# A change to a kernel

A Trainium2 kernel in raw Bass. Each change is traced through the code before it is run; then its result is given, and at the end why.

## The inputs

From the reference program:

~~~python
D_MODEL = 1024
BATCH = 1
SEQ = 512
DEPTH = 2
WINDOWS = (128, 512, 2048)
DILATIONS = (1, 4, 16)
N_GROUPS = 3
HEADS_PER_GROUP = 8
HEAD_DIM = 128
N_ATTN_HEADS = N_GROUPS * HEADS_PER_GROUP
ATTN_OUT_WIDTH = HEADS_PER_GROUP * HEAD_DIM
QKV_WIDTH = N_GROUPS * 3 * HEADS_PER_GROUP * HEAD_DIM
NUM_BUCKETS = 32
MAX_DISTANCE = 2048
LRU_WIDTH = D_MODEL
LRU_BLOCKS = 4
LRU_BLOCK_WIDTH = LRU_WIDTH // LRU_BLOCKS
LRU_CONV_WIDTH = 4
LRU_C = 8.0
D_FF = 3 * D_MODEL
FFN_CONV_WIDTH = 3
RMS_EPS = 1e-6
NEG_INF = -1e30
N_ATTN_LAYERS = (DEPTH + 1) // 2
N_LRU_LAYERS = DEPTH // 2
HEAD_DIM_2 = 64
Q_BLOCK = 128
ROPE_THETA = 10000.0
EPS = 1e-6
NSA_HEADS = 8
NSA_KV_GROUPS = 2
NSA_CMP_LEN = 32
NSA_CMP_STRIDE = 16
NSA_CMP_HIDDEN = 128
NSA_SEL_LEN = 64
NSA_SEL_TOPK = 16
NSA_WINDOW = 512
FORCE_SCORE = 1e9
NSA_WIDTH = NSA_HEADS * HEAD_DIM_2
NSA_KV_WIDTH = NSA_KV_GROUPS * HEAD_DIM_2
FOX_HEADS = 8
FOX_WIDTH = FOX_HEADS * HEAD_DIM_2
MEM_LEN = 256
MEM_HEADS = 4
N_BRANCH = 3
def setup_inputs(seed=0):
    out = dict(first_inputs(seed))
    for name, value in second_inputs(seed + 1).items():
        if name != "x":
            out[name + "_2"] = value
    return out
def setup_inputs(seed=0):
    import zlib
    import numpy as np
    out = dict(_drawn_inputs(seed))
    spreads = {}
    factors = {'lru_ga_b': 8.0,
     'lru_gx_b': 8.0,
     'mem_2': 2.729,
     'norm_g_2': 6.051,
     'mem_norm_g_2': 8.0,
     'nsa_q_norm_2': 8.0,
     'nsa_k_norm_2': 8.0,
     'cmp_pe_k_2': 8.0,
     'cmp_w1_k_2': 3.739,
     'cmp_w2_k_2': 3.663,
     'cmp_pe_v_2': 8.0,
     'fox_q_norm_2': 8.0,
     'fox_k_norm_2': 8.0,
     'mem_q_norm_2': 8.0,
     'mem_k_norm_2': 8.0}
    for name, (base, spread) in spreads.items():
        noise = np.random.default_rng([zlib.crc32(name.encode()), seed]).standard_normal(out[name].shape)
        drawn = base * np.exp(spread * noise) if base else spread * noise
        out[name] = __import__('jax').numpy.asarray(drawn.astype(out[name].dtype))
    for name, factor in factors.items():
        out[name] = (out[name] * factor).astype(out[name].dtype)
    return out
~~~

## The kernel

This version passes the check below. Parts that the changes do not touch are left out, as marked.

~~~python
from contextlib import ExitStack
import numpy as np
import concourse.bass as bass
from concourse import mybir
F32 = mybir.dt.float32
F32R = mybir.dt.float32r
BF16 = mybir.dt.bfloat16
I32 = mybir.dt.int32
ACT = mybir.ActivationFunctionType
ALU = mybir.AluOpType
AX_X = mybir.AxisListType.X
P = 128
T = 512
D = 1024
DC = D // P
TT = T // P
FC = 3 * D // P
NEG = -1.0e30
SLOTS = 3
EPS = 1e-6
HEADS = 8
GROUPS = 3
DIL = 4
BIAS_W = T + 2 * P
HD = 64
M = 256
MT = M // P
CMP_L, CMP_S = 32, 16
NC = T // CMP_S - 1
LAYER_COLS = 2 * DC + 9 + 2 * CMP_L + P + HD
C_NORM, C_MEMNORM, C_GAINS, C_PE, C_W2 = 0, DC, 2 * DC, 2 * DC + 9, 2 * DC + 9 + 2 * CMP_L
G_NSA_Q, G_CMP_K, G_SEL_K, G_WIN_K, G_FOX_Q, G_FOX_K, G_MEM_Q, G_MEM_K, G_FOX_BIAS = range(9)
K_COS, K_SIN, K_ROT, K_MASK, K_CMASK, K_HALF, K_SEL, K_PART = 0, T, 2 * T, 2 * T + P, 2 * T + 2 * P, 2 * T + 3 * P, 2 * T + 3 * P + 2, 2 * T + 3 * P + 10
CONST_COLS = K_PART + 3
F_ROW = 64
N_COLS = 8 * 8
class Signal:
    def __init__(self, sem):
        self.sem, self.n, self.value, self.counted, self.engine = sem, 0, {}, False, None
    def on(self, instruction, key=None, by=1):
        instruction.then_inc(self.sem, by)
        if not self.counted:
            assert self.engine in (None, instruction.name), "events of one semaphore come from one engine"
            self.engine = instruction.name
        self.n += by
        self.value[key] = self.n
        return self.sem, self.n
    def __getitem__(self, key):
        return self.sem, self.value[key] if self.counted else 1
class Signals:
    def __init__(self, nc, ctx):
        self.every = []
        def new(name):
            self.every.append(Signal(ctx.enter_context(nc.semaphore(name))))
            return self.every[-1]
        self.unit_loaded = [new(f"unit_loaded_{s}") for s in range(SLOTS)]
        self.gains_loaded, self.ident_loaded = new("gains_loaded"), new("ident_loaded")
        self.x_loaded = [new(f"x_loaded_{k}") for k in range(DC // 2)]
        self.lru_loaded, self.taps_loaded = new("lru_cols_loaded"), new("taps_loaded")
        self.bias_loaded = [new(f"bias_loaded_{s}") for s in range(2)]
        self.consts_loaded = new("consts_loaded")
        self.w1_loaded, self.mem_loaded = new("cmp_w1_loaded"), new("mem_loaded")
        self.out_stored = new("out_stored")
        self.unit_hi, self.unit_split = new("unit_hi_done"), new("unit_split")
        self.unit_multiplied = new("unit_multiplied")
        self.tokens_summed, self.factor_spread = new("tokens_summed"), new("factor_spread")
        self.logits_ready, self.turned = new("logits_ready"), new("turned")
        self.weighted, self.rows_turned = new("values_weighted"), new("rows_turned")
        self.rotated, self.compressed = new("rotated"), new("compressed")
        self.hi_done, self.squared = new("hi_done"), new("squared")
        self.wide_ready, self.bank_copied = new("factor_wide_ready"), new("bank_copied")
        self.exponentials, self.turned_out = new("exponentials_done"), new("turned_copied_out")
        self.rows_out, self.act_step = new("rows_copied_out"), new("function_applied")
        self.forget_biased = new("forget_biased")
        self.ones_set = new("ones_set")
        self.lo_done, self.factor_found = new("lo_done"), new("factor_found")
        self.evicted, self.residual_added = new("bank_evicted"), new("residual_added")
        self.squares_added, self.dve_step = new("squares_added"), new("vector_step_done")
        self.biased, self.maximum, self.normalized = new("logits_biased"), new("maximum_found"), new("rows_normalized")
        self.stored, self.roped = new("output_stored"), new("roped")
        self.prepared, self.gate_rows, self.short_turned_out = new("layer_prepared"), new("gate_rows_ready"), new("short_turned_copied_out")
class Counting:
    def __init__(self, name):
        self.name = name
    def op(self, *args, **kw):
        return self
    matmul = activation = dma_start = op
    tensor_tensor = scalar_tensor_tensor = tensor_scalar = tensor_copy = op
    tensor_tensor_scan = reduce_max = reciprocal = memset = op
    wait_ge = then_inc = op
class Area:
    def __init__(self, nc, at):
        self.nc, self.at = nc, at
    def take(self, name, shape, dt=F32):
        t = self.nc.alloc_sbuf_tensor_at(name, shape, dt, offset=self.at)
        size = 1
        for n in shape[1:]:
            size *= n
        self.at += -(-size * (2 if dt == BF16 else 4) // 32) * 32
        return t
class Factor:
    def __init__(self, area, name, n_tiles=TT, heads=False):
        self.by_token = area.take(f"{name}_by_token", [P, TT])
        self.wide = area.take(f"{name}_wide", [P, n_tiles * P])
        if heads:
            self.by_head = area.take(f"{name}_by_head", [P, 2 * TT])
            self.by_square = {h: area.take(f"{name}_square{h}", [P, h * TT]) for h in (1, 2)}
        self.tmp = [area.take(f"{name}_tmp{j}", [P, TT]) for j in range(2)]
class Norm:
    def __init__(self, name, src, gain, hi, lo, sq, r, n_tiles=TT, banks=(7, 6), heads=False):
        self.name, self.src, self.gain, self.hi, self.lo, self.sq, self.r = name, src, gain, hi, lo, sq, r
        self.n_tiles, self.n, self.banks, self.heads = n_tiles, n_tiles * P, banks, heads
        self.wide = r.wide[:, 0:n_tiles * P]
    def head_factor(self, heads):
        r, w = self.r, self.n_tiles * heads
        return (r.by_token if heads == 1 else r.by_head)[:, 0:w], r.by_square[heads][:, 0:w]
class Core:
    def __init__(self, nc, ctx, t):
        self.nc, self.t, self.s = nc, t, Signals(nc, ctx)
        self.bank = [ctx.enter_context(nc.psum_tensor(f"bank{b}", [P, T], F32)) for b in range(8)]
        a = Area(nc, 1152)
        self.w_raw = [a.take(f"w_raw{s}", [P, D]) for s in range(SLOTS)]
        self.w_hi = [a.take(f"w_hi{s}", [P, D], F32R) for s in range(SLOTS)]
        self.w_lo = [a.take(f"w_lo{s}", [P, D], F32R) for s in range(SLOTS)]
        self.x = a.take("x_res", [P, DC, T])
        self.narrow = [a.take(f"narrow{j}", [P, 8]) for j in range(3)]
        self.ident, self.ones = a.take("ident", [P, P]), a.take("ones", [P, P])
        self.gains = a.take("gains", [P, N_COLS])
        self.lru, self.taps = a.take("lru_cols", [P, 72]), a.take("taps", [P, 16 * FC])
        self.block_one(a.at)
        self.block_two(a.at)
        self.u = 0
    def block_one(self, at):
        a = Area(self.nc, at)
        self.rate = a.take("log_a_rate", [P, DC])
        self.hi, self.lo = a.take("in_hi", [P, DC, T], F32R), a.take("in_lo", [P, DC, T], F32R)
        self.y, self.acc = a.take("out_y", [P, DC, T]), a.take("out_squares", [P, T])
        self.sq = [a.take(f"square{j}", [P, T]) for j in range(2)]
        self.r = Factor(a, "factor")
        stage = a.at
        a = Area(self.nc, stage)
        self.oh, self.ol = a.take("attn_o_hi", [P, DC, T], F32R), a.take("attn_o_lo", [P, DC, T], F32R)
        self.decay = [a.take(f"decay_work{j}", [P, DC]) for j in range(4)]
        self.q = [[a.take(f"q{s}{g}", [P, DIL, P]) for g in range(GROUPS)] for s in range(2)]
        self.k = [[a.take(f"k{s}{g}", [P, DIL, P]) for g in range(GROUPS)] for s in range(2)]
        self.v = [[a.take(f"v{s}{g}", [P, TT, P]) for g in range(GROUPS)] for s in range(2)]
        self.vt = [a.take(f"vt{g}", [P, DIL, P]) for g in range(GROUPS)]
        self.bias = [a.take(f"bias{s}", [P, DIL * T + 2 * P]) for s in range(2)]
        self.logit = [a.take(f"logit{s}", [P, BIAS_W]) for s in range(2)]
        self.pt = [a.take(f"pt{s}", [P, BIAS_W]) for s in range(2)]
        self.stat = [a.take(f"stat{s}", [P, 4]) for s in range(2)]
        a = Area(self.nc, stage)
        self.hid_hi, self.hid_lo = a.take("ffn_hidden_hi", [P, FC, T], F32R), a.take("ffn_hidden_lo", [P, FC, T], F32R)
        self.cg = [a.take(f"ffn_g{j}", [P, T]) for j in range(2)]
        self.cv = [a.take(f"ffn_v{j}", [P, T]) for j in range(2)]
        self.raw = [a.take(f"ffn_raw{j}", [P, T]) for j in range(2)]
        a = Area(self.nc, stage)
        self.xb = a.take("xb", [P, DC, T])
        self.sh, self.sl = a.take("split_hi", [P, DC, T], F32R), a.take("split_lo", [P, DC, T], F32R)
        self.ga, self.gx, self.th = (a.take(n, [P, DC, T]) for n in ("gate_a", "gate_x", "tanh_sqrt_h"))
        self.lru_t = [a.take(f"lru_t{j}", [P, T]) for j in range(2)]
        self.lru_raw = [a.take(f"lru_raw{j}", [P, T]) for j in range(2)]
    def block_two(self, at):
        right = Area(self.nc, 220608)
        self.maskb, self.identb = right.take("mask_bf", [P, 2 * P], BF16), right.take("ident_bf", [P, P], BF16)
        self.cols = right.take("both_layers_cols", [P, 2, LAYER_COLS])
        self.kk = right.take("consts", [P, CONST_COLS])
        a = Area(self.nc, at)
        a.at += -(-LAYER_COLS * 4 // 32) * 32
        self.zh, self.zl = a.take("z_hi", [P, DC, T], F32R), a.take("z_lo", [P, DC, T], F32R)
        self.zr = Factor(a, "z_factor", heads=True)
        self.o_all = a.take("o_all", [P, 12, T])
        flat = self.o_all[:, :, :].rearrange("p a b -> p (a b)")
        self.w1 = flat[:, 0:CMP_L * P]
        self.xw = flat[:, CMP_L * P:CMP_L * (P + 2 * NC)].rearrange("p (l n) -> p l n", l=CMP_L)
        inner = a.at
        self.nsa_q, self.mem_q = a.take("nsa_q", [P, 4, T]), a.take("mem_q", [P, 4, T])
        self.sel_k, self.win_k = a.take("sel_k", [P, T]), a.take("win_k", [P, T])
        self.sel_v, self.win_v = a.take("sel_v", [P, TT, P]), a.take("win_v", [P, TT, P])
        self.mem_k, self.mem_v = a.take("mem_k", [P, 4, M]), a.take("mem_v", [P, MT, T])
        self.cmp_k, self.cmp_v = a.take("cmp_k", [P, NC]), a.take("cmp_v", [NC, P])
        self.gate = a.take("gate_rows", [P, TT, 32])
        self.fox_base, self.fox_rhs = a.take("fox_base", [P, T], BF16), a.take("fox_rhs", [P, T], BF16)
        work = a.at
        self.ep_sq = [a.take(f"ep_sq{j}", [P, T]) for j in range(2)]
        self.ep_vt = [a.take(f"ep_vt{j}", [P, T]) for j in range(2)]
        self.ep_rope = [a.take(f"ep_rope{j}", [P, T]) for j in range(2)]
        self.ep_nar = [[a.take(f"ep_nar{s}{j}", [P, 2 * TT]) for j in range(3)] for s in range(2)]
        self.ep_wide = [a.take(f"ep_wide{j}", [P, T]) for j in range(2)]
        self.kc = [a.take(n, [P, T]) for n in ("cmp_src_k", "cmp_src_v")]
        self.gs, self.fr = a.take("gate_cols", [P, T]), a.take("forget", [P, T])
        self.fw = [a.take(f"forget_work{j}", [P, T]) for j in range(3)]
        self.mem_sq = [a.take(f"mem_square{j}", [P, M]) for j in range(2)]
        self.mem_r = Factor(a, "mem_factor", MT, heads=True)
        self.hid = a.take("cmp_hidden", [P, 2 * NC])
        self.parts = [a.take(f"fox_part{j}", [P, T], BF16) for j in range(3)]
        self.cmp_sq = a.take("cmp_squares", [P, NC])
        self.cmp_nar = [a.take(f"cmp_nar{j}", [NC, 2]) for j in range(3)]
        self.cmp_wide = a.take("cmp_wide", [NC, P])
        a = Area(self.nc, 196032)
        self.ml, self.mh, self.mem = a.take("mem_lo", [P, DC, M], F32R), a.take("mem_hi", [P, DC, M], F32R), a.take("mem_in", [P, DC, M])
        a = Area(self.nc, 196032)
        self.fox_v, self.fox_k, self.fox_q = (a.take(n, [P, 4, T]) for n in ("fox_v", "fox_k", "fox_q"))
        a = Area(self.nc, work)
        self.at_p = [a.take(f"at_p{j}", [P, T]) for j in range(3)]
        self.at_pt = [a.take(f"at_pt{j}", [P, T]) for j in range(3)]
        self.at_st = [a.take(f"at_st{j}", [P, 6]) for j in range(6)]
        self.nq = [a.take(f"nsa_q_half{j}", [P, T]) for j in range(2)]
        self.fq = [a.take(f"fox_q_half{j}", [P, T]) for j in range(2)]
        self.fb = [a.take(f"fox_base_head{j}", [P, T], BF16) for j in range(2)]
        self.o_rows = [a.take(f"o_rows{j}", [P, TT, P]) for j in range(3)]
        a = Area(self.nc, inner)
        self.zoh, self.zol = a.take("oz_hi", [P, 12, T], F32R), a.take("oz_lo", [P, 12, T], F32R)
        late = a.at
        self.silu = [a.take(f"silu{j}", [P, T]) for j in range(3)]
        a = Area(self.nc, late)
        self.uh, self.ul = a.take("u_hi", [P, DC, T], F32R), a.take("u_lo", [P, DC, T], F32R)
    def gain(self, kind, layer):
        k = (kind * 2 + layer) * DC
        return self.gains[:, k:k + DC]
    def norms(self):
        return {
            "attn": Norm("attn", self.x, self.gain(0, 0), self.hi, self.lo, self.sq, self.r),
            "ffn0": Norm("ffn0", self.x, self.gain(2, 0), self.hi, self.lo, self.cg, self.r),
            "lru": Norm("lru", self.x, self.gain(0, 1), self.hi, self.lo, self.lru_t, self.r),
            "ffn1": Norm("ffn1", self.x, self.gain(2, 1), self.hi, self.lo, self.cg, self.r),
        }
    def layer_norm(self, layer):
        return Norm(("z", layer), self.x, self.cols[:, layer, C_NORM:C_NORM + DC], self.zh, self.zl, self.ep_sq, self.zr, heads=True)
    def memory_norm(self, layer):
        return Norm(("mem", layer), self.mem, self.cols[:, layer, C_MEMNORM:C_MEMNORM + DC], self.mh, self.ml, self.mem_sq, self.mem_r,
                    MT, banks=(4, 4), heads=True)
KINDS = [("v", 0), ("v", 1), ("v", 2), ("q", 0), ("k", 0), ("q", 1), ("k", 1), ("q", 2), ("k", 2)]
def unit_order():
    out = [("qkv", 9 * h + j) for h in range(HEADS) for j in range(9)]
    out += [("attn_out", n) for n in range(DC)]
    for layer in range(2):
        if layer:
            out += [("lru_in", n) for n in range(DC)] + [("lru_gates", b) for b in range(4)]
            out += [("lru_gb", n) for n in range(DC)] + [("lru_out", n) for n in range(DC)]
        out += [("up", layer, n, half) for n in range(FC) for half in range(2)]
        out += [("down", layer, n, q) for n in range(DC) for q in range(3)]
    for layer in range(2):
        out += [("z", layer, m) for m in range(35)]
        out += [("silu", layer, n) for n in range(12)]
        for i in range(4):
            out += [("merge", layer, i, j) for j in range(6)] + [("branch", layer, i, br) for br in range(3)]
        out += [("w_out", layer, n) for n in range(DC)]
    return out
def pe_unit(pe, c, key, jobs):
    assert c.order[c.u] == key, (c.order[c.u], key)
    hi, lo = c.w_hi[c.u % SLOTS], c.w_lo[c.u % SLOTS]
    pe.wait_ge(*c.s.unit_split[c.u])
    for out, tiles, start, stop in jobs:
        for n, (tile, rh, rl) in enumerate(tiles):
            w = slice(tile * P, tile * P + P)
            pe.matmul(out, hi[:, w], rh, start=start and n == 0, stop=False)
            pe.matmul(out, hi[:, w], rl, start=False, stop=False)
            last = pe.matmul(out, lo[:, w], rh, start=False, stop=stop and n == len(tiles) - 1)
    pe_unit_done(c, key, last)
def pe_unit_done(c, key, last):
    _, value = c.s.unit_multiplied.on(last, c.u)
    c.s.unit_multiplied.value[key] = value
    c.u += 1
def pe_project(pe, c, key, out, hi, lo, k0=0, start=True, stop=True):
    pe_unit(pe, c, key, [(out, [(k, hi[:, k0 + k, :], lo[:, k0 + k, :]) for k in range(DC)], start, stop)])
def pe_together(pe, c, keys, outs, hi, lo, ready):
    first = c.u
    assert c.order[first:first + len(keys)] == keys
    for k in range(DC):
        if ready(k):
            pe.wait_ge(*ready(k))
        w = slice(k * P, k * P + P)
        for u, out in enumerate(outs):
            if k == 0:
                pe.wait_ge(*c.s.unit_split[first + u])
            wh, wl = c.w_hi[(first + u) % SLOTS], c.w_lo[(first + u) % SLOTS]
            pe.matmul(out, wh[:, w], hi[:, k, :], start=k == 0, stop=False)
            pe.matmul(out, wh[:, w], lo[:, k, :], start=False, stop=False)
            last = pe.matmul(out, wl[:, w], hi[:, k, :], start=False, stop=k == DC - 1)
            if k == DC - 1:
                pe_unit_done(c, keys[u], last)
        yield
def pe_sum_tokens(pe, c, bank, sq, n_tiles, first, last, key):
    for t in range(n_tiles):
        m = pe.matmul(bank[:, t:t + 1], sq[:, t * P:t * P + P], c.ones[:, 0:1], start=first and t == 0, stop=last, skip_group_check=True)
    c.s.tokens_summed.on(m, key)
def pe_spread(pe, c, bank, r, n_tiles, key):
    for t in range(n_tiles):
        m = pe.matmul(bank[:, t * P:t * P + P], r[:, t:t + 1].to_broadcast([P, P]), c.ident[:, :], is_transpose=True)
    c.s.factor_spread.on(m, key)
def pe_norm_sum(pe, c, z, k):
    pe.wait_ge(*c.s.squared[z.name, k])
    pe_sum_tokens(pe, c, c.bank[z.banks[0]], z.sq[k % 2], z.n_tiles, k == 0, k == DC - 1, (z.name, k))
def pe_norm_spread(pe, c, z):
    pe.wait_ge(*c.s.factor_found[z.name])
    pe_spread(pe, c, c.bank[z.banks[1]], z.r.by_token, z.n_tiles, z.name)
def pe_norm_start(pe, c, z, keys):
    pieces = pe_together(pe, c, keys[0:2], [c.bank[0][:, :], c.bank[1][:, :]], z.hi, z.lo, lambda k: c.s.lo_done[z.name, k])
    for k in range(DC):
        next(pieces)
        pe_norm_sum(pe, c, z, k)
    for _ in pieces:
        pass
    pe_project(pe, c, keys[2], c.bank[2][:, :], z.hi, z.lo)
    pe_norm_spread(pe, c, z)
    pe.wait_ge(*c.s.wide_ready[z.name])
def pe_post_begin(pe, c, name):
    pe.wait_ge(*c.s.squares_added[name, DC - 1])
    pe.wait_ge(*c.s.bank_copied[name, DC - 1])
    pe_sum_tokens(pe, c, c.bank[7], c.acc, TT, True, True, ("post", name))
    pe.wait_ge(*c.s.factor_found["post", name])
    pe_spread(pe, c, c.bank[6], c.narrow[0], TT, ("post", name))
def act_norm_chunk(act, c, z, k):
    c.s.hi_done.on(act.activation(z.hi[:, k, :], z.src[:, k, :], ACT.Copy, scale=z.gain[:, k:k + 1]), (z.name, k))
    if k >= 2:
        act.wait_ge(*c.s.tokens_summed[z.name, k - 2])
    c.s.squared.on(act.activation(z.sq[k % 2][:, 0:z.n], z.src[:, k, :], ACT.Square), (z.name, k))
def act_norm_wide(act, c, z):
    act.wait_ge(*c.s.factor_spread[z.name])
    c.s.wide_ready.on(act.activation(z.wide, c.bank[z.banks[1]][:, 0:z.n], ACT.Copy), z.name)
def dve_norm_chunk(dve, c, z, k):
    dve.wait_ge(*c.s.hi_done[z.name, k])
    c.s.lo_done.on(dve.scalar_tensor_tensor(z.lo[:, k, :], z.src[:, k, :], z.gain[:, k:k + 1], z.hi[:, k, :].bitcast(F32),
                                            ALU.mult, ALU.subtract), (z.name, k))
def dve_rsqrt(dve, c, r, ss, tmp, scale, factor=None):
    m, a = tmp
    step = c.s.dve_step
    if factor is None:
        d = step.on(dve.tensor_scalar(m, ss, scale, EPS, ALU.mult, ALU.add))
    else:
        d = step.on(dve.scalar_tensor_tensor(m, ss, scale, factor[1], ALU.mult, ALU.mult))
        dve.wait_ge(*d)
        d = step.on(dve.tensor_scalar(m, m, EPS, None, ALU.add))
    dve.wait_ge(*d)
    d = step.on(dve.tensor_scalar(a.bitcast(I32), m.bitcast(I32), 1, None, ALU.logical_shift_right))
    dve.wait_ge(*d)
    d = step.on(dve.tensor_scalar(r.bitcast(I32), a.bitcast(I32), -1.0, float(0x5F3759DF), ALU.mult, ALU.add))
    for turn in range(3):
        dve.wait_ge(*d)
        d = step.on(dve.tensor_tensor(a, r, r, ALU.mult))
        dve.wait_ge(*d)
        d = step.on(dve.scalar_tensor_tensor(a, a, -0.5, m, ALU.mult, ALU.mult))
        dve.wait_ge(*d)
        last = dve.scalar_tensor_tensor(r, a, 1.5, r, ALU.add, ALU.mult)
        if turn < 2 or factor is not None:
            d = step.on(last)
    if factor is not None:
        dve.wait_ge(*d)
        last = dve.tensor_tensor(r, r, factor[0], ALU.mult)
    return last
def dve_norm_factor(dve, c, z):
    dve.wait_ge(*c.s.tokens_summed[z.name, DC - 1])
    n, r = z.n_tiles, z.r
    found = dve_rsqrt(dve, c, r.by_token[:, 0:n], c.bank[z.banks[0]][:, 0:n], [a[:, 0:n] for a in r.tmp], 1.0 / D)
    c.s.factor_found.on(found, z.name)
def dve_norm_heads(dve, c, z):
    n, r = z.n_tiles, z.r
    dve.wait_ge(*c.s.factor_found[z.name])
    c.s.dve_step.on(dve.tensor_tensor(r.by_square[1][:, 0:n], r.by_token[:, 0:n], r.by_token[:, 0:n], ALU.mult))
    d = c.s.dve_step.on(dve.tensor_copy(r.by_head[:, 0:2 * n].rearrange("p (t h) -> p t h", h=2), r.by_token[:, 0:n].unsqueeze(2).to_broadcast([P, n, 2])))
    dve.wait_ge(*d)
    c.s.prepared.on(dve.tensor_tensor(r.by_square[2][:, 0:2 * n], r.by_head[:, 0:2 * n], r.by_head[:, 0:2 * n], ALU.mult), z.name)
def dve_post_begin(dve, c, name, gain):
    dve.wait_ge(*c.s.tokens_summed["post", name])
    r, m, a = [b[:, 0:TT] for b in c.narrow]
    c.s.factor_found.on(dve_rsqrt(dve, c, r, c.bank[7][:, 0:TT], (m, a), 1.0 / D), ("post", name))
    dve.wait_ge(*c.s.factor_spread["post", name])
    dve_post_scale(dve, c, name, gain, 0)
def dve_post_scale(dve, c, name, gain, k):
    c.s.dve_step.on(dve.scalar_tensor_tensor(c.sq[k % 2][:, :], c.y[:, k, :], gain[:, k:k + 1], c.bank[6][:, :], ALU.mult, ALU.mult), (name, k))
def dve_post_chunk(dve, c, name, gain, k):
    if k + 1 < DC:
        if k >= 1:
            dve.wait_ge(*c.s.residual_added[name, k - 1])
        dve_post_scale(dve, c, name, gain, k + 1)
    dve.wait_ge(*c.s.dve_step[name, k])
    c.s.residual_added.on(dve.tensor_tensor(c.x[:, k, :], c.x[:, k, :], c.sq[k % 2][:, :], ALU.add), (name, k))
def act_norm_start(act, c, z, came):
    for k in range(DC):
        act.wait_ge(*came(k))
        act_norm_chunk(act, c, z, k)
    act_norm_wide(act, c, z)
def dve_norm_start(dve, c, z, post=None, gain=None):
    if post:
        dve_post_begin(dve, c, post, gain)
    for k in range(DC + 1):
        if post and k < DC:
            dve_post_chunk(dve, c, post, gain, k)
        if k >= 1:
            dve_norm_chunk(dve, c, z, k - 1)
    dve_norm_factor(dve, c, z)
    if z.heads:
        dve_norm_heads(dve, c, z)
    dve.wait_ge(*c.s.wide_ready[z.name])
def pe_out(pe, c, name, keys, hi, lo, banks, pieces=1, ready=None, begun=0):
    for n in range(begun, DC):
        if n >= len(banks):
            pe.wait_ge(*c.s.bank_copied[name, n - len(banks)])
        for q in range(pieces):
            if ready and n == begun and ready(q):
                pe.wait_ge(*ready(q))
            pe_project(pe, c, keys[n * pieces + q], c.bank[banks[n % len(banks)]][:, :], hi, lo, q * DC, q == 0, q == pieces - 1)
def act_out(act, c, name, keys, banks, pieces=1):
    for n in range(DC):
        b = c.bank[banks[n % len(banks)]]
        act.wait_ge(*c.s.unit_multiplied[keys[n * pieces + pieces - 1]])
        if n >= 2:
            act.wait_ge(*c.s.squares_added[name, n - 2])
        c.s.squared.on(act.activation(c.sq[n % 2][:, :], b[:, :], ACT.Square), (name, n))
        c.s.bank_copied.on(act.activation(c.y[:, n, :], b[:, :], ACT.Copy), (name, n))
def dve_out(dve, c, name):
    d = c.s.dve_step.on(dve.memset(c.acc[:, :], 0.0))
    for n in range(DC):
        dve.wait_ge(*d)
        dve.wait_ge(*c.s.squared[name, n])
        d = c.s.squares_added.on(dve.tensor_tensor(c.acc[:, :], c.acc[:, :], c.sq[n % 2][:, :], ALU.add), (name, n))
def residues(ap):
    return ap.rearrange("p (u r) -> p r u", r=DIL)
def in_order(ap, kind, g):
    return ap.rearrange("p (a b) -> p a b", a=TT) if g == 0 and kind != "q" else residues(ap)
def pe_logits_one(pe, c, a, r):
    s = a % 2
    pe.wait_ge(*(c.s.biased[a, r - 1] if r else c.s.evicted["qkv", 9 * a + 8]))
    q, k = c.q[s], c.k[s]
    pe.matmul(c.bank[3][:, :], q[0][:, r, :], k[0][:, :, :].rearrange("p a b -> p (a b)"), start=True, stop=True)
    pe.matmul(c.bank[4][:, 0:P], q[1][:, r, :], k[1][:, r, :], start=True, stop=True)
    c.s.logits_ready.on(pe.matmul(c.bank[4][:, P:2 * P], q[2][:, r, :], k[2][:, r, :], start=True, stop=True), (a, r))
# ... lines 429 to 441 left out
def pe_values_one(pe, c, a, r):
    s = a % 2
    pe.wait_ge(*c.s.turned_out["act", a, r])
    pe.wait_ge(*c.s.short_turned_out["attn", a, r])
    if r == 0 and a:
        pe.wait_ge(*c.s.stored["attn", a - 1])
    rows = [c.v[s][0][:, j, :] for j in range(TT)] + [c.v[s][1][:, r, :], c.v[s][2][:, r, :]]
    for j, vj in enumerate(rows):
        m = pe.matmul(c.bank[7][:, r * P:r * P + P], vj, c.pt[r % 2][:, j * P:j * P + P], start=j == 0, stop=j == 5)
    c.s.weighted.on(m, (a, r))
# ... lines 452 to 496 left out
def act_turned_out_one(act, c, a, r):
    act.wait_ge(*c.s.turned[a, r])
    if r >= 2 or a:
        act.wait_ge(*c.s.weighted[(a, r - 2) if r >= 2 else (a - 1, r + 2)])
    c.s.turned_out.on(act.activation(c.pt[r % 2][:, 0:T], c.bank[5][:, :], ACT.Copy), ("act", a, r))
def act_exp_one(act, c, a, r):
    w, st = c.logit[r % 2], c.stat[r % 2]
    act.wait_ge(*c.s.maximum[a, r])
    c.s.exponentials.on(act.activation(w[:, :], w[:, :], ACT.Exp, bias=st[:, 1:2], accum_out=st[:, 2:3]), (a, r))
def act_finish_one(act, c, a):
    act.wait_ge(*c.s.weighted[a, DIL - 1])
    c.s.hi_done.on(act.activation(c.oh[:, a, :].rearrange("p (u r) -> p u r", r=DIL), c.bank[7][:, :].rearrange("p (r u) -> p u r", r=DIL), ACT.Copy),
                   ("attn_o", a))
# ... lines 510 to 559 left out
def dve_turned_out_one(dve, c, a, r):
    dve.wait_ge(*c.s.turned[a, r])
    if r >= 2 or a:
        dve.wait_ge(*c.s.weighted[(a, r - 2) if r >= 2 else (a - 1, r + 2)])
    c.s.short_turned_out.on(dve.tensor_copy(c.pt[r % 2][:, T:BIAS_W], c.bank[6][:, 0:2 * P]), ("attn", a, r))
def dve_finish_one(dve, c, a):
    dve.wait_ge(*c.s.hi_done["attn_o", a])
    c.s.stored.on(dve.tensor_tensor(c.ol[:, a, :].rearrange("p (u r) -> p u r", r=DIL), c.bank[7][:, :].rearrange("p (r u) -> p u r", r=DIL),
                                    c.oh[:, a, :].bitcast(F32).rearrange("p (u r) -> p u r", r=DIL), ALU.subtract), ("attn", a))
# ... lines 569 to 605 left out
def act_log_sigmoid(act, c, e, v, name):
    d = c.s.act_step.on(act.activation(e, v, ACT.Abs))
    act.wait_ge(*d)
    c.s.act_step.on(act.activation(e, e, ACT.Exp, scale=-1.0), name)
def dve_log_sigmoid(dve, c, out, v, w, name, key):
    e, z2, p = w
    step = c.s.dve_step
# ... lines 613 to 640 left out
def dve_decay(dve, c):
    dve.wait_ge(*c.s.lru_loaded["all"])
    lam, *w = c.decay
    c.s.prepared.on(dve.tensor_copy(lam[:, :], c.lru[:, :].rearrange("p (n k) -> p k n", k=8)[:, 7, 0:DC]), "decay")
    yield from dve_log_sigmoid(dve, c, c.rate[:, :], lam[:, :], [a[:, :] for a in w], "decay", "decay")
    dve.wait_ge(*c.s.dve_step["decay"])
    c.s.prepared.on(dve.tensor_scalar(c.rate[:, :], c.rate[:, :], 8.0, None, ALU.mult), "rate")
# ... lines 648 to 657 left out
    def ready(q):
        return c.s.lo_done["hid", layer, FC - 1 if q == 2 else FC - 7] if q in (0, 2) else None
# ... lines 660 to 720 left out
def act_lru_parts(act, c, n):
    act.wait_ge(*c.s.dve_step["conv", n, 3])
    c.s.hi_done.on(act.activation(c.sh[:, n, :], c.xb[:, n, :], ACT.Copy), ("lru", n, "conv"))
def act_lru(act, c, z, post):
# ... lines 725 to 731 left out
    act_lru_parts(act, c, DC - 1)
    cols = c.lru[:, 0:64].rearrange("p (n k) -> p k n", k=8)
    for b in range(4):
        banks = [c.bank[4 * ((b + 1) % 2) + q] for q in range(4)]
        act.wait_ge(*c.s.unit_multiplied["lru_gates", b])
        for n in range(2):
            ch = 2 * b + n
            act.activation(c.ga[:, ch, :], banks[n][:, :], ACT.Sigmoid, bias=cols[:, 5, ch:ch + 1])
            e = act.activation(c.gx[:, ch, :], banks[2 + n][:, :], ACT.Sigmoid, bias=cols[:, 6, ch:ch + 1])
            d = c.s.act_step.on(e, ("gate_x", ch))
        c.s.act_step.value["gate", b] = d[1]
# ... lines 743 to 759 left out
def dve_lru_parts(dve, c, n):
    dve.wait_ge(*c.s.hi_done["lru", n, "conv"])
    c.s.lo_done.on(dve.tensor_tensor(c.sl[:, n, :], c.xb[:, n, :], c.sh[:, n, :].bitcast(F32), ALU.subtract), ("lru", n, "conv"))
def dve_lru_gb(dve, c, z, ch):
    dve.wait_ge(*c.s.unit_multiplied["lru_gb", ch])
    c.s.evicted.on(dve.tensor_tensor(c.xb[:, ch, :], c.bank[ch][:, :], z.wide, ALU.mult), ("lru_gb", ch))
def dve_lru(dve, c, z, post, post_gain):
    dve_norm_start(dve, c, z, post, post_gain)
    step = c.s.dve_step
# ... lines 769 to 812 left out
    def __init__(self, m, kind, dst, gain=None, rope=False, heads=2, memory=False):
        self.m, self.kind, self.dst, self.gain, self.rope, self.heads, self.memory = m, kind, dst, gain, rope, heads, memory
        self.n = M if memory else T
        self.tiles = self.n // P
        self.turn = 0
# ... lines 818 to 837 left out
def later(every, m):
    def of(i):
        return every[i] if 0 <= i < len(every) else None
    if of(m - 4) and of(m - 4).rope:
        yield "rope", of(m - 4)
    if of(m - 3) and of(m - 3).kind == "norm":
        yield "spread", of(m - 3)
    if of(m - 1) and of(m - 1).kind != "value":
        yield {"norm": "sums", "rows": "turn", "gates": "gates", "key": "rope"}[of(m - 1).kind], of(m - 1)
def layer_begins(c, layer):
    return c.s.residual_added["w_out", layer - 1, DC - 1] if layer else c.s.prepared["layer", 0]
def same_turn(every, s, back, heads=None):
    for x in every:
        if x.kind == s.kind and x.turn == s.turn - back and heads in (None, x.heads):
            return x
    return None
def last_wide(every, s):
    found = [x for x in every if x.kind == "norm" and x.heads == 2 and x.turn < s.turn and x.turn % 2 == s.turn % 2]
    return found[-1] if found else None
def pe_projections(pe, c, layer):
    z, zm, every = c.layer_norm(layer), c.memory_norm(layer), slots(c)
    compressed, memory = pe_compressed(pe, c, layer), pe_memory(pe, c, zm)
# ... lines 860 to 879 left out
def pe_later(pe, c, layer, what, s, every):
    if what == "sums":
        pe.wait_ge(*c.s.squared["ep", layer, s.m])
        if c.free[7]:
            pe.wait_ge(*c.free[7])
        rhs = c.kk[:, K_HALF:K_HALF + 2] if s.heads == 2 else c.ones[:, 0:1]
        for t in range(s.tiles):
            m = pe.matmul(c.bank[7][:, t * s.heads:(t + 1) * s.heads], c.ep_sq[s.turn % 2][:, t * P:t * P + P], rhs,
# ... lines 888 to 901 left out
    elif what == "rope":
        pe.wait_ge(*(c.s.stored["ep", layer, s.m] if s.kind == "norm" else c.s.evicted["z", layer, s.m]))
        if c.free[5]:
            pe.wait_ge(*c.free[5])
        c.s.rotated.on(pe.matmul(c.bank[5][:, :], c.kk[:, K_ROT:K_ROT + P], s.dst, start=True, stop=True), (layer, s.m))
        c.free[5] = c.s.dve_step["rot", layer, s.m]
    elif what == "turn":
# ... lines 909 to 922 left out
    compressed, memory = act_compressed(act, c, layer), act_memory(act, c, zm)
# ... lines 924 to 940 left out
def act_epilogue(act, c, layer, s, every):
# ... lines 942 to 948 left out
    elif s.kind == "gates":
        act.wait_ge(*c.s.evicted["z", layer, s.m])
        c.s.act_step.on(act.activation(c.gs[0:32, :], c.gs[0:32, :], ACT.Sigmoid), ("gates", layer))
        bias = c.cols[F_ROW:P, layer, C_GAINS + G_FOX_BIAS:C_GAINS + G_FOX_BIAS + 1]
        c.s.forget_biased.on(act.activation(c.fr[F_ROW:P, :], c.fr[F_ROW:P, :], ACT.Identity, bias=bias), layer)
def dve_projections(dve, c, layer):
    z, zm, every = c.layer_norm(layer), c.memory_norm(layer), slots(c)
    compressed, memory, forget = dve_compressed(dve, c, layer), dve_memory(dve, c, layer, zm), dve_forget(dve, c, layer)
# ... lines 957 to 997 left out
def dve_later(dve, c, layer, what, s, every, z):
# ... lines 999 to 1009 left out
    elif what == "spread":
        dve.wait_ge(*c.s.factor_spread["ep", layer, s.m])
        dve.wait_ge(*c.s.bank_copied["z", layer, s.m])
        gain = c.cols[:, layer, C_GAINS + s.gain:C_GAINS + s.gain + 1]
        c.s.stored.on(dve.scalar_tensor_tensor(s.dst, s.dst, gain, c.bank[6][:, 0:s.n], ALU.mult, ALU.mult), ("ep", layer, s.m))
    elif what == "rope":
        dve.wait_ge(*c.s.rotated[layer, s.m])
        if s.kind == "norm":
            dve.wait_ge(*c.s.roped[layer, 0 if s.turn == 0 else same_turn(every, s, 1).m])
        c.s.dve_step.on(dve.tensor_tensor(c.ep_rope[0][:, :], s.dst, c.kk[:, K_COS:K_COS + T], ALU.mult))
        d = c.s.dve_step.on(dve.tensor_tensor(c.ep_rope[1][:, :], c.bank[5][:, :], c.kk[:, K_SIN:K_SIN + T], ALU.mult), ("rot", layer, s.m))
        dve.wait_ge(*d)
        c.s.roped.on(dve.tensor_tensor(s.dst, c.ep_rope[0][:, :], c.ep_rope[1][:, :], ALU.add), (layer, s.m))
# ... lines 1023 to 1025 left out
def dve_widen(dve, c, wide, r, tokens, tiles, key):
    out = wide[0:tokens, 0:tiles * P].rearrange("p (h d) -> p h d", d=HD)
    c.s.prepared.on(dve.tensor_copy(out, r.unsqueeze(2).to_broadcast([tokens, 2 * tiles, HD])), key)
def pe_memory(pe, c, z):
    yield
    yield
    for k in range(1, DC):
        pe_norm_sum(pe, c, z, k - 1)
        yield
    pe_norm_sum(pe, c, z, DC - 1)
    yield
    yield
    pe_norm_spread(pe, c, z)
    c.free[4] = c.s.wide_ready[z.name]
def act_memory(act, c, z):
    _, layer = z.name
    c.s.mem_loaded.on(act.dma_start(c.mem[:, :, :].rearrange("p a b -> p (a b)"), c.t["mem"]), layer, 16)
    yield
    act.wait_ge(*c.s.mem_loaded[layer])
    for k in range(DC):
        act_norm_chunk(act, c, z, k)
        yield
    yield
    yield
    act_norm_wide(act, c, z)
# ... lines 1051 to 1063 left out
def pe_compress(pe, c, layer, which):
    yield
    b = c.bank[3]
    pe.wait_ge(*c.s.prepared["xw", layer, which])
    pe.wait_ge(*c.s.w1_loaded[layer, which])
    pe.wait_ge(*c.free[3])
    for l in range(CMP_L):
        m = pe.matmul(b[:, 0:2 * NC], c.w1[:, l * P:l * P + P], c.xw[:, l, :], start=l == 0, stop=l == CMP_L - 1)
    c.s.compressed.on(m, (layer, which))
    yield
def pe_compressed(pe, c, layer):
    cb, w2 = c.bank[3], c.cols[:, layer, C_W2:C_W2 + P + HD]
    yield from pe_compress(pe, c, layer, 0)
    pe.wait_ge(*c.s.act_step["cmp", layer, 0])
# ... lines 1078 to 1080 left out
    if c.free[7]:
        pe.wait_ge(*c.free[7])
    c.s.tokens_summed.on(pe.matmul(c.bank[7][0:NC, 0:2], c.cmp_sq[:, :], c.kk[:, K_HALF:K_HALF + 2], start=True, stop=True), ("cmp", layer))
    c.free[7] = c.s.factor_found["cmp", layer]
    c.free[3] = c.s.squared["cmp", layer]
# ... lines 1086 to 1097 left out
def act_compress(act, c, layer, which):
    yield
    act.wait_ge(*c.s.compressed[layer, which])
    if which:
        act.wait_ge(*c.s.compressed[layer, "keys"])
    c.s.act_step.on(act.activation(c.hid[:, :], c.bank[3][:, 0:2 * NC], ACT.Silu), ("cmp", layer, which))
    yield
# ... lines 1105 to 1120 left out
def dve_compress(dve, c, layer, which):
# ... lines 1122 to 1127 left out
    for g in range(2):
        rows = slice(g * HD, (g + 1) * HD)
        for half in range(2):
            x = c.kc[which][rows, half * CMP_S:half * CMP_S + NC * CMP_S].rearrange("p (n l) -> p l n", l=CMP_S)
            e = c.cols[rows, layer, pe_col + half * CMP_S:pe_col + (half + 1) * CMP_S].unsqueeze(2).to_broadcast([HD, CMP_S, NC])
            m = dve.tensor_tensor(c.xw[rows, half * CMP_S:(half + 1) * CMP_S, g * NC:(g + 1) * NC], x, e, ALU.add)
    c.s.prepared.on(m, ("xw", layer, which))
    yield
    yield
def dve_compressed(dve, c, layer):
# ... lines 1138 to 1146 left out
    dve.wait_ge(*c.s.squared["cmp", layer])
    gain = c.cols[:, layer, C_GAINS + G_CMP_K:C_GAINS + G_CMP_K + 1]
    c.s.stored.on(dve.scalar_tensor_tensor(c.cmp_k[:, :], c.cmp_k[:, :], gain, c.bank[6][:, 0:NC], ALU.mult, ALU.mult), ("cmp", layer))
    yield from dve_compress(dve, c, layer, 1)
def dve_forget(dve, c, layer):
    k, w, parts, step = c.kk, c.fw, c.parts, c.s.dve_step
    lo, hi, top = slice(F_ROW, P), slice(F_ROW + 32, P), slice(F_ROW, F_ROW + 32)
    raw, rest, acc = c.fr, w[1], w[2]
# ... lines 1155 to 1185 left out
    def __init__(self, layer, n, i, j, kind):
        self.layer, self.n, self.i, self.j, self.kind = layer, n, i, j, kind
        self.q, self.keys, self.scale, self.width = slice(i * P, i * P + P), (i + 1) * P, HD ** -0.5, HD
        self.which = {"cmp": 0, "sel": 1, "win": 2}.get(kind)
        if kind == "cmp":
            self.keys = NC
        if kind == "mem":
            self.keys, self.scale, self.width = M, P ** -0.5, P
        self.rows, self.tiles = min(self.keys, P), (self.keys + P - 1) // P
        self.index = self.t = None
def tasks_of(layer, n):
    def tile(i):
        out = [Task(layer, n, i, j, kind) for j in range(2) for kind in ("cmp", "sel", "win")]
        return out + [Task(layer, n, i, j, "fox") for j in range(2)] + [Task(layer, n, i, 0, "mem")]
    out = []
    for a, b in ((0, 3), (1, 2)):
        for pair in zip(tile(a), tile(b)):
            out += pair
    for index, t in enumerate(out):
        t.index, t.t = index, (layer * 4 + n) * len(out) + index
    return out
def values_of(c, t):
    n, j = t.n, t.j
    if t.kind == "cmp":
        return [c.cmp_v[:, j * HD:(j + 1) * HD]]
    if t.kind == "mem":
        return [c.mem_v[:, s, n * P:(n + 1) * P] for s in range(MT)]
    if t.kind == "fox":
        return [c.fox_v[:, s, n * P + j * HD:n * P + (j + 1) * HD] for s in range(t.i + 1)]
    return [(c.sel_v if t.kind == "sel" else c.win_v)[:, s, j * HD:(j + 1) * HD] for s in range(t.i + 1)]
# ... lines 1216 to 1257 left out
def pe_turn(pe, c, t):
    b, p = c.bank[3 + t.index % 2], c.at_p[t.index % 3]
    pe.wait_ge(*c.s.exponentials[t.t])
    if t.index >= 2:
        pe.wait_ge(*c.s.turned_out[t.t - 2])
    elif t.index == 0 and t.n:
        pe.wait_ge(*c.s.rows_out["back", t.layer, t.n - 1, 1])
    for s in range(t.tiles):
        m = pe.matmul(b[0:t.rows, s * P:s * P + P], p[:, s * P:s * P + t.rows], c.ident[:, :], is_transpose=True)
    c.s.turned.on(m, t.t)
def pe_output(pe, c, t):
    o, pt, values = c.bank[5 + t.index % 2][:, 0:t.width], c.at_pt[t.index % 3], values_of(c, t)
    pe.wait_ge(*c.s.turned_out[t.t])
    if t.index >= 2:
        pe.wait_ge(*c.s.stored[t.t - 2])
    for s, v in enumerate(values):
        m = pe.matmul(o, pt[0:t.rows, s * P:s * P + P], v, start=s == 0, stop=s == len(values) - 1)
    c.s.weighted.on(m, t.t)
# ... lines 1276 to 1304 left out
def dve_attend(dve, c, layer):
    step = c.s.dve_step
# ... lines 1307 to 1312 left out
    for n in range(4):
# ... lines 1314 to 1318 left out
        for j in range(2):
            d = dve.tensor_scalar(c.fb[j][:, :], c.fox_base[:, :], c.kk[:, K_SEL + 2 * n + j:K_SEL + 2 * n + j + 1], None, ALU.mult)
        c.s.prepared.on(d, ("staged", layer, n))
        for now in range(len(tasks) + 5):
# ... lines 1323 to 1350 left out
def dve_store(dve, c, t):
    st, o = c.at_st[t.index % 6], c.bank[5 + t.index % 2][:, 0:t.width]
    out = c.o_rows[{"fox": 1, "mem": 2}.get(t.kind, 0)][:, t.i, t.j * HD:t.j * HD + t.width]
    factor = st[:, 4:5] if t.which is None else st[:, 5:6]
    dve.wait_ge(*c.s.weighted[t.t])
    dve.wait_ge(*c.s.dve_step["factor", t.t])
    if t.kind in ("sel", "win"):
        dve.wait_ge(*c.s.stored[t.t - 2])
        m = dve.scalar_tensor_tensor(out, o, factor, out, ALU.mult, ALU.add)
    else:
        m = dve.tensor_scalar(out, o, factor, None, ALU.mult)
    c.s.stored.on(m, t.t)
def pe_silu(pe, c, layer):
    z = c.layer_norm(layer)
    for n in range(12):
        if n >= 3:
            pe.wait_ge(*c.s.evicted["silu", layer, n - 3])
        pe_project(pe, c, ("silu", layer, n), c.bank[n % 3][:, :], z.hi, z.lo)
def act_silu(act, c, layer):
    for n in range(12):
        s = c.silu[n % 3]
        act.wait_ge(*c.s.evicted["silu", layer, n])
        c.s.act_step.on(act.activation(s[:, :], s[:, :], ACT.Silu), ("silu", layer, n))
        act.wait_ge(*c.s.dve_step["silu", layer, n])
        c.s.hi_done.on(act.activation(c.zoh[:, n, :], s[:, :], ACT.Copy), ("silu", layer, n))
# ... lines 1376 to 1409 left out
    def ready(k):
        return c.s.lo_done["merge", layer, 2, 1] if k == 0 else c.s.lo_done["merge", layer, 3, 1] if k == DC - 2 else None
# ... lines 1412 to 1418 left out
def act_merge(act, c, layer):
    g = [c.o_all[:, j, :] for j in range(6)]
    for i in range(4):
        for j in range(6):
            act.wait_ge(*c.s.evicted["merge", layer, i, j])
            c.s.act_step.on(act.activation(g[j], g[j], ACT.Sigmoid), ("merge", layer, i, j))
        for e in range(2):
            act.wait_ge(*c.s.dve_step["sum", layer, i, e])
            c.s.hi_done.on(act.activation(c.uh[:, 2 * i + e, :], g[3 * e], ACT.Copy), ("merge", layer, i, e))
def dve_merge(dve, c, layer):
    z, g, step = c.layer_norm(layer), [c.o_all[:, j, :] for j in range(6)], c.s.dve_step
# ... lines 1430 to 1468 left out
def act_program(act, c):
# ... lines 1470 to 1483 left out
    act.wait_ge(*c.s.squares_added[("down", 1), DC - 1])
    c.s.consts_loaded.on(act.dma_start(c.kk[:, :], t["consts"]), "consts", 16)
    for layer in range(2):
        c.s.consts_loaded.on(act.dma_start(c.cols[:, layer, :], t["layer_cols"][layer]), ("cols", layer), 16)
    for layer in range(2):
        act_projections(act, c, layer)
# ... lines 1490 to 1495 left out
def dve_program(dve, c):
# ... lines 1497 to 1506 left out
    for k in range(DC):
        dve_post_chunk(dve, c, ("down", 1), c.gain(3, 1), k)
    dve.wait_ge(*c.s.consts_loaded["cols", 1])
    dve.wait_ge(*c.s.residual_added[("down", 1), DC - 1])
    dve.tensor_copy(c.identb[:, :], c.ident[:, :])
    c.s.prepared.on(dve.tensor_copy(c.maskb[:, :], c.kk[:, K_MASK:K_MASK + 2 * P]), ("layer", 0))
    for layer in range(2):
        dve_projections(dve, c, layer)
# ... lines 1515 to 1517 left out
def pool_program(pool, c):
    for u in range(len(c.order)):
        s = u % SLOTS
        pool.wait_ge(*c.s.unit_loaded[s][u])
        if u >= SLOTS:
            pool.wait_ge(*c.s.unit_multiplied[u - SLOTS])
        d = c.s.unit_hi.on(pool.tensor_scalar(c.w_hi[s][:, :], c.w_raw[s][:, :], 1.0, 0.0, ALU.mult, ALU.add))
        pool.wait_ge(*d)
        c.s.unit_split.on(pool.tensor_tensor(c.w_lo[s][:, :], c.w_raw[s][:, :], c.w_hi[s][:, :].bitcast(F32), ALU.subtract), u)
def sp_program(sp, c):
    for u in range(len(c.order)):
        s = u % SLOTS
        if u >= SLOTS:
            sp.wait_ge(*c.s.unit_split[u - SLOTS])
        c.s.unit_loaded[s].on(sp.dma_start(c.w_raw[s][:, :], c.t["units"][u]), u, 16)
def build(nc, t, out):
    with ExitStack() as ctx:
        c = Core(nc, ctx, {**t, "out": out})
        c.order = unit_order()
        counting = [Counting(name) for name in ("SyncE", "GpSimd", "TensorE", "ScalarE", "VectorE")]
        for engines in (counting, [nc.sync, nc.gpsimd, nc.tensor, nc.scalar, nc.vector]):
            for program, engine in zip((sp_program, pool_program, pe_program, act_program, dve_program), engines):
                program(engine, c)
            for signal in c.s.every:
                signal.counted, signal.n = True, 0
            c.u = 0
def _bucket(dist):
    half = 16
    d = np.maximum(dist, 1).astype(np.float64)
    large = half + (np.log(d / half) / np.log(2048 / half) * half).astype(np.int32)
    return np.where(dist < half, dist, np.minimum(large, 31)).astype(np.int32)
def _bias_rows(rel_bias):
    u = np.arange(P)
    out = np.empty((HEADS, P, DIL * T + 2 * P), np.float32)
    def put(lo, m, valid, dil, g):
        rows = rel_bias[_bucket(np.clip(m, 0, P) * dil)]
        for h in range(HEADS):
            out[h, :, lo:lo + m.shape[1]] = np.where(valid, rows[:, :, g * HEADS + h], np.float32(NEG))
    for r in range(DIL):
        m = (DIL * u + r)[:, None] - np.arange(T)[None, :]
# ... lines 1558 to 1562 left out
def _cols(v):
    return np.ascontiguousarray(v.reshape(-1, P).T)
def _units(w):
    k, n = w.shape
    w = w.reshape(k // D, DC, P, n // P, P)
    return w.transpose(3, 0, 2, 1, 4).reshape(n // P * (k // D), P, D)
def _feature_major(x):
    return np.ascontiguousarray(x.T.reshape(DC, P, x.shape[0]).transpose(1, 0, 2).reshape(P, -1))
def _layout_one(i):
    f = {k: np.asarray(v) for k, v in i.items()}
# ... lines 1573 to 1576 left out
    def ffn(layer):
        up = _units(f["ffn_w_up"][layer])
        return [up.reshape(2, FC, P, D).transpose(1, 0, 2, 3).reshape(2 * FC, P, D), _units(f["ffn_w_down"][layer])]
# ... lines 1580 to 1600 left out
def _layout_two(i):
    f = {k[:-2]: np.asarray(v) for k, v in i.items() if k.endswith("_2")}
    pair = np.concatenate([np.r_[n * HD:(n + 1) * HD, (n + 4) * HD:(n + 5) * HD] for n in range(4)])
    zero = np.zeros((D, 8), np.float32)
    parts, cols, w1 = [], [], []
    for layer in range(2):
        w = f["w_in"][layer]
# ... lines 1608 to 1626 left out
        one = [two(f["nsa_q_norm"][layer]), *[two(f["nsa_k_norm"][layer][j]) for j in range(3)], two(f["fox_q_norm"][layer]),
               two(f["fox_k_norm"][layer]), f["mem_q_norm"][layer], f["mem_k_norm"][layer], fb]
        cols.append(np.concatenate([
            _cols(f["norm_g"][layer]), _cols(f["mem_norm_g"][layer]), np.stack(one, axis=1),
            two(f["cmp_pe_k"][layer].T), two(f["cmp_pe_v"][layer].T),
# ... lines 1632 to 1654 left out
    part = np.stack([inside & (p % 32 // 8 == j) for j in range(3)], axis=1)
    consts = np.concatenate([np.cos(ang), np.sin(ang), rot, mask, cmask.reshape(P, P), halves, sel, part], axis=1)
    return parts, {
        "mem": _feature_major(f["mem"][0]), "layer_cols": np.stack(cols), "cmp_w1": np.stack(w1),
        "consts": consts.astype(np.float32),
    }
def _layout(inputs):
    one, a = _layout_one(inputs)
    two, b = _layout_two(inputs)
    return {**a, **b, "units": np.concatenate(one + two)}
def kernel(**inputs):
    import concourse.bacc as bacc
    from concourse.bass_utils import run_bass_kernel_spmd
    arrays = _layout(inputs)
    nc = bacc.Bacc("TRN2", target_bir_lowering=False, num_devices=1, dynamic_dma_scratch_size=1024)
    t = {n: nc.dram_tensor("in_" + n, a.shape, mybir.dt.from_np(a.dtype), kind="ExternalInput").ap() for n, a in arrays.items()}
    out = nc.dram_tensor("out", (P, DC * T), F32, kind="ExternalOutput").ap()
    build(nc, t, out)
    r = run_bass_kernel_spmd(nc, [{"in_" + n: a for n, a in arrays.items()}], core_ids=[0])
    y = r.results[0]["out"].reshape(P, DC, T)
    return np.ascontiguousarray(y.transpose(2, 1, 0).reshape(1, T, D))
~~~

## The check

Each version is built for the chip and then run in the instruction-level simulator with its race detector on. The run must end, and the outputs must be finite and agree with the reference within bounds. A version can fail by a data race, a semaphore race, a deadlock, NaN or inf, wrong values, a read of memory that it has not written, or a refusal by the build. The simulator fills memory that was never written with NaN and refuses most reads of bytes that still belong to an earlier tile.

## Change 1, to the kernel above

~~~diff
--- before.py
+++ after.py
@@ -92,11 +92,13 @@
     def __init__(self, nc, at):
         self.nc, self.at = nc, at
     def take(self, name, shape, dt=F32):
-        t = self.nc.alloc_sbuf_tensor_at(name, shape, dt, offset=self.at)
-        size = 1
+        size = 2 if dt == BF16 else 4
         for n in shape[1:]:
             size *= n
-        self.at += -(-size * (2 if dt == BF16 else 4) // 32) * 32
+        step = 512 if size >= 512 else 32
+        self.at = -(-self.at // step) * step
+        t = self.nc.alloc_sbuf_tensor_at(name, shape, dt, offset=self.at)
+        self.at += -(-size // 32) * 32
         return t
 class Factor:
     def __init__(self, area, name, n_tiles=TT, heads=False):
@@ -161,12 +163,11 @@
         self.lru_t = [a.take(f"lru_t{j}", [P, T]) for j in range(2)]
         self.lru_raw = [a.take(f"lru_raw{j}", [P, T]) for j in range(2)]
     def block_two(self, at):
-        right = Area(self.nc, 220608)
+        right = Area(self.nc, 219648)
+        self.kk = right.take("consts", [P, CONST_COLS])
+        self.cols = right.take("both_layers_cols", [P, 2, LAYER_COLS])
         self.maskb, self.identb = right.take("mask_bf", [P, 2 * P], BF16), right.take("ident_bf", [P, P], BF16)
-        self.cols = right.take("both_layers_cols", [P, 2, LAYER_COLS])
-        self.kk = right.take("consts", [P, CONST_COLS])
         a = Area(self.nc, at)
-        a.at += -(-LAYER_COLS * 4 // 32) * 32
         self.zh, self.zl = a.take("z_hi", [P, DC, T], F32R), a.take("z_lo", [P, DC, T], F32R)
         self.zr = Factor(a, "z_factor", heads=True)
         self.o_all = a.take("o_all", [P, 12, T])
@@ -197,9 +198,9 @@
         self.cmp_sq = a.take("cmp_squares", [P, NC])
         self.cmp_nar = [a.take(f"cmp_nar{j}", [NC, 2]) for j in range(3)]
         self.cmp_wide = a.take("cmp_wide", [NC, P])
-        a = Area(self.nc, 196032)
+        a = Area(self.nc, 195072)
         self.ml, self.mh, self.mem = a.take("mem_lo", [P, DC, M], F32R), a.take("mem_hi", [P, DC, M], F32R), a.take("mem_in", [P, DC, M])
-        a = Area(self.nc, 196032)
+        a = Area(self.nc, 195072)
         self.fox_v, self.fox_k, self.fox_q = (a.take(n, [P, 4, T]) for n in ("fox_v", "fox_k", "fox_q"))
         a = Area(self.nc, work)
         self.at_p = [a.take(f"at_p{j}", [P, T]) for j in range(3)]
~~~

### Trace

1. The diff, in order.
- `Area.take`: the size is computed first. Items of 512 bytes or more now start on a multiple of 512, smaller ones on 32. Every buffer taken through an `Area` moves.
- `block_two`, right area: the start goes from 220608 to 219648 and the order becomes `kk`, `cols`, `maskb`, `identb`. The 1152-byte skip before `zh` goes.
- `mem_lo/mem_hi/mem_in` and `fox_v/fox_k/fox_q`: both areas start at 195072 instead of 196032.
- No semaphore, PSUM bank, shape or instruction changes.

2. Common part, in bytes.
- `w_raw` starts at 1536. The nine weight buffers end at 38400, `x` at 54784 and `narrow` at 54880.
- `ident` starts at 55296 and `ones` ends at 56320. `gains` ends at 56576 and `lru` at 56864.
- `taps` (1536 bytes) runs from 57344 to 58880. Both blocks therefore start at 58880, where the old value was 57600.

3. Block one.
- `rate` ends at 58912. `hi` runs 59392..75776, `lo` to 92160, `y` to 108544, `acc` to 110592 and `sq` to 114688.
- In the factor, `wide` is 115200..117248, and the stage starts at 117312.
- Attention: `oh` 117760, `ol` ends at 150528, `decay` at 150656. `q` starts at 151040, and the 21 tiles of 2048 end at 194048. `bias` ends at 212480, `logit` at 218624, `pt` at 224768 and `stat` at 224832.
- FFN: the hidden pair ends at 216064, `cg` at 220160, `cv` at 224256 and `raw` at 228352.
- The LRU buffers end at 224256.
- All of these stay below 224 KiB, which is 229376.

4. Right area.
- `CONST_COLS` is 1421, so `kk` takes 5684 bytes from 219648 and ends, padded, at 225344.
- `cols` is 2*281*4 = 2248 bytes, from 225792 to 228064.
- `maskb` is exactly 512 bytes, from 228352 to 228864, and `identb` ends at 229120.
- The sum leaves 256 bytes, so space does not refuse it.

5. Does the `kk` DMA now land on live FFN data? It covers the end of `cg[1]`, both `cv` and part of `raw[0]`. The act queue first executes `act.wait_ge(*c.s.squares_added[("down", 1), DC - 1])`. That event follows the down projections, which consume the finished hidden parts. The later post chunks touch `y`, `sq` and `x`, all below 114688. `cols` lands on `raw` behind the same wait, and `maskb` begins where `raw` ends. This closes.

6. Does removing the skip expose something? The new `zh` is 59392..75776 and `zl` ends at 92160, exactly where `y` starts. `layer_begins` gives `prepared["layer", 0]`, which is issued after `dve.wait_ge(*c.s.residual_added[("down", 1), DC - 1])`. `y` and `zl` are now disjoint. This closes.

7. Rest of block two.
- `zr`: `by_token` 92160, `wide` 92672..94720, small items to 94880.
- `o_all` runs 95232..119808, so `inner` is 119808.
- `nsa_q` and `mem_q` end at 136192, the four key and value tiles at 144384, and `mem_k`/`mem_v` at 152576.
- `cmp_k` ends at 152704. `cmp_v` (512 bytes) is 153088..153600, `gate` ends at 154112, and the two fox bf16 tiles end at 156160. `work` is 156160.

8. From `work`.
- `ep_sq`, `ep_vt` and `ep_rope` end at 168448, and the six `ep_nar` at 168640.
- `ep_wide` is 168960..173056, `kc` ends at 177152, `gs`/`fr` at 181248, `fw` at 187392 and `mem_sq` at 189440.
- In `mem_r`, `by_token` ends at 189472, `wide` is 189952..190976, and the small items end at 191136.
- `hid` ends at 191392. `parts` is 191488..194560, `cmp_sq` ends at 194688 and `cmp_nar` at 194784.
- `cmp_wide`, `[NC, P]` fp32, has 512 bytes per partition and takes the 512 step: 195072..195584.

9. Is that really past the boundary? The old total ended at 192544 against 196032, a slack of 3488. Rounding and the new base add 128+512+480+352+384+320+480+96+288 = 3040, and the boundary fell by 960. Since 3488-3040-960 = -512, all of `cmp_wide` lies on partitions 0..30 of the first 512 bytes of `ml`. That is `ml[:, 0, 0:128]`, and also `fox_v[:, 0, 0:128]`.

10. Are the lifetimes disjoint?
- `dve_norm_chunk` writes `z.lo[:, 0, :]` for the memory norm, and `act_memory` feeds one chunk per yield from the start of its generator.
- `pe_memory` needs all eight chunk sums and more yields before `pe_norm_spread`. The memory projections read every `ml` chunk as the moving operand.
- `dve_widen` writes `cmp_wide` for the compressed-key factor, whose generator runs beside the memory generator: `compressed, memory, forget = ...`. The key half is a short chain of a few yields, so its write probably falls after `ml` chunk 0 is written and before the memory projections read it.
- The slot order and the call sites are left out, so this placement is likely, not shown. No printed wait protects `ml` from `dve_widen`, whose bytes were apart from it before.

11. What would the chip see? `ml` and `cmp_wide` are both written by VectorE, and TensorE takes the `prepared` event before spreading `cmp_wide`. In that placement the later `ml` read is ordered, finite and initialised, but it takes normalisation factors in place of the low halves. For 31 features and memory tokens 0..127 the residue, normally near rounding size, becomes a reciprocal RMS. The memory q and k gains are scaled by 8, so the logits amplify the error. If instead `cmp_wide` were written during the memory projections, the two accesses could be unordered, which would be a race. If it came after `fox_v` was evicted, values would again be wrong.

12. Other neighbours.
- Attention scratch from 156160 ends at 185344. `silu` ends at 175104.
- `ul` ends at 201728, reaching into `ml` but not `mh` at 203264. VectorE writes `ml` of layer 1 after the `w_out` residual, which follows the reads of `ul`.
- `mem` ends at 219648, exactly where `kk` begins. These close.

13. Forecast: the 512-byte overlap is certain from the printed sizes. Its most likely effect is finite, wrong memory keys and values; a race is second. A pass would need lifetimes that happen not to meet, and the left-out lines do not settle that.

Verdict before the run: it gives wrong values (chance of passing: 13 in 100).

### Result

The version passed the check. It also gave the right result on a Trainium2 chip.

## Why change 1 passed

A near version read memory that it had not written, or went out of bounds:

~~~text
RuntimeError: Attempt to read data for sbuf tensor mem_lo_197 (id: 154) accessed memory that's potentially conflicting with
  - cmp_wide_196 (line 100, 
~~~

From that version to this one:

~~~diff
--- before.py
+++ after.py
@@ -199,7 +199,7 @@
         self.cmp_nar = [a.take(f"cmp_nar{j}", [NC, 2]) for j in range(3)]
         self.cmp_wide = a.take("cmp_wide", [NC, P])
-        a = Area(self.nc, 194560)
+        a = Area(self.nc, 195072)
         self.ml, self.mh, self.mem = a.take("mem_lo", [P, DC, M], F32R), a.take("mem_hi", [P, DC, M], F32R), a.take("mem_in", [P, DC, M])
-        a = Area(self.nc, 194560)
+        a = Area(self.nc, 195072)
         self.fox_v, self.fox_k, self.fox_q = (a.take(n, [P, 4, T]) for n in ("fox_v", "fox_k", "fox_q"))
         a = Area(self.nc, work)
~~~

The tightest place is `cmp_wide` against `mem_lo`. The changed `take` rounds items of 512 bytes or more up to 512, and block two starts at 58880 = 115 * 512, so `zh` needs no padding.

From there, `o_all` is 94720..119296, `work` starts at 155648, `parts` ends at 194048 and `cmp_nar` at 194272. `cmp_wide` ([NC, P], 512 bytes per partition) is therefore 194560..195072.

The line `a = Area(self.nc, 195072)` starts `ml` at the next byte, with no gap. The top also meets exactly: `mem` and `fox_q` end at 219648, where `kk` starts, and `identb` ends at 229120, below 224 KiB (229376, the SBUF page).

The near version starts both areas at 194560. There `ml` would share 194560..195072 with `cmp_wide`, the pair its message names: a read of `mem_lo_197` "potentially conflicting with" `cmp_wide_196`. `fox_v` would start there too, but the printed part of the message does not name it.

The deciding rule is the check's refusal of most reads of bytes that still belong to an earlier tile, with addresses from the code. Before the change the layout ended at 192544 and the boundary was 196032. Rounding and the new base add 2528 and the boundary falls 960, which uses exactly the 3488 bytes of slack. This version's chip result was right; the near version on a chip is not run.

The trace in hindsight. Step 6 broke the count: "The new `zh` is 59392..75776". That is the start of `hi` in block one, where `self.rate = a.take("log_a_rate", [P, DC])` comes first and forces a round-up from 58912. Block two has no such item once the skip is removed, and 58880 is already a multiple of 512. So `zh` is 58880..75264, and `zl` ends at 91648, which is 512 below `y` rather than exactly at it.

Steps 7 and 8, and in step 12 the addresses of the attention scratch, `silu` and `ul`, carry the same 512 bytes; the addresses of `mh` and `mem` in step 12 are right. The sum in step 9 contains a false 512: without it the growth is 2528, and 3488 - 2528 - 960 = 0, not -512. Dividing 58880 by 512 would have shown this.

Steps 10 and 11 then followed an overlap that does not exist, and step 13 called it certain. Step 11 also expected wrong values from such an overlap, although the check states that it refuses most reads of bytes that still belong to an earlier tile; the near run was stopped that way. The second fault named, a race, rests on the same overlap, so the passing version does not have it.

To carry over. When an allocator's alignment and hard-coded area starts change together, run each area from its own base and test whether that base is already aligned, instead of reusing an address from another area. A verdict that turns on one alignment step needs that sum repeated.
